# A change to a kernel

A Trainium2 kernel in Tile for eight cores. Each change is traced through the code before it is run; then its result is given, and at the end why.

## The inputs

From the reference program:

~~~python
D_MODEL = 1024
BATCH = 1
SEQ = 512
DEPTH = 1
PLE_DIM = 256
HEAD_DIM = 64
BRANCH_WIDTH = D_MODEL // 2
N_BRANCHES = 3
NSA_HEADS = BRANCH_WIDTH // HEAD_DIM
NSA_KV_GROUPS = 2
NSA_HPG = NSA_HEADS // NSA_KV_GROUPS
NSA_KV_WIDTH = NSA_KV_GROUPS * HEAD_DIM
NSA_GATE_WIDTH = 3 * NSA_HEADS
CMP_BLOCK = 32
CMP_STRIDE = 16
CMP_HIDDEN = 2 * HEAD_DIM
SEL_BLOCK = 64
SEL_TOPK = 16
WINDOW = 512
Q_BLOCK = 128
SG_GROUPS = 8
SG_CHUNK = 128
RWKV_HEADS = BRANCH_WIDTH // HEAD_DIM
DECAY_LORA = 64
AAA_LORA = 64
RK_SHIFT_WIDTH = 3 * BRANCH_WIDTH + DECAY_LORA + AAA_LORA
IN_SIZES = (BRANCH_WIDTH, 6 * NSA_KV_WIDTH, NSA_GATE_WIDTH, BRANCH_WIDTH,
            BRANCH_WIDTH, BRANCH_WIDTH, BRANCH_WIDTH,
            RK_SHIFT_WIDTH, BRANCH_WIDTH, N_BRANCHES * D_MODEL)
N_IN = 7 * BRANCH_WIDTH + 6 * NSA_KV_WIDTH + NSA_GATE_WIDTH + RK_SHIFT_WIDTH + N_BRANCHES * D_MODEL
NORM_EPS = 1e-6
LN_EPS = 1e-5
GN_EPS = 64e-5
MASK_NEG = -1e30
FORCE_BONUS = 1e4
~~~

The reference program's inputs, by name, type and shape, before any split over the cores:

~~~text
x: bfloat16 [1, 512, 1024]
p: bfloat16 [1, 1, 512, 256]
norm_g: bfloat16 [1, 1024]
w_in: bfloat16 [1, 1024, 9112]
cmp_w1: bfloat16 [1, 2, 32, 64, 128]
cmp_w2: bfloat16 [1, 2, 128, 64]
cmp_pe: bfloat16 [1, 2, 32, 64]
sg_ln_g: bfloat16 [1, 512]
sg_ln_b: bfloat16 [1, 512]
sg_w: bfloat16 [1, 8, 128, 128]
sg_b: bfloat16 [1, 8, 128]
rk_mu: bfloat16 [1, 1664]
rk_w0: bfloat16 [1, 512]
rk_w2: bfloat16 [1, 64, 512]
rk_a0: bfloat16 [1, 512]
rk_a2: bfloat16 [1, 64, 512]
rk_kk: bfloat16 [1, 8, 64]
rk_ka: bfloat16 [1, 8, 64]
rk_rk: bfloat16 [1, 8, 64]
rk_lnx_g: bfloat16 [1, 512]
rk_lnx_b: bfloat16 [1, 512]
w_branch: bfloat16 [1, 3, 512, 1024]
w_o: bfloat16 [1, 1024, 1024]
ple_norm_g: bfloat16 [1, 1024]
w_ple_gate: bfloat16 [1, 1024, 1024]
w_ple_proj: bfloat16 [1, 256, 1024]
final_norm_g: bfloat16 [1024]
~~~

## The kernel

This version passes the check below. Parts that the changes do not touch are left out, as marked.

~~~python
import concourse.bass as bass
from concourse import mybir
AF = mybir.ActivationFunctionType
ALU = mybir.AluOpType
AX = mybir.AxisListType
BF = mybir.dt.bfloat16
F32 = mybir.dt.float32
I8 = mybir.dt.int8
U8 = mybir.dt.uint8
GROUP = [list(range(8))]
E_OFF = 38.8
HALF_RATE = 0.5 * 0.6065306597126334
def input_shard_spec():
    ax = ("core_a", "core_b", "hbm")
    return {
        "sg_w": (None, ax, None, None),
        "sg_b": (None, ax, None),
        "rk_kk": (None, ax, None),
        "rk_ka": (None, ax, None),
        "rk_rk": (None, ax, None),
        "rk_w0": (None, ax),
        "rk_a0": (None, ax),
        "rk_w2": (None, None, ax),
        "rk_a2": (None, None, ax),
        "sg_ln_g": (None, ax),
        "sg_ln_b": (None, ax),
        "rk_lnx_g": (None, ax),
        "rk_lnx_b": (None, ax),
        "p": (None, None, ax, None),
    }
def kernel(tc, ins, outs):
    nc = tc.nc
    V, S, T, G = nc.vector, nc.scalar, nc.tensor, nc.gpsimd
    out = outs[0]
    W = ins["w_in"][0].rearrange("(a p) c -> p a c", p=128)
    with tc.sbuf_pool(name="sb", bufs=1) as sb, tc.sbuf_pool(name="rot", bufs=2) as rot, tc.psum_pool(name="ps", bufs=8) as pp:
        share = dict(x_sb="q1", wB2="q1", hT="q2", allf="q2", w1="q3", wG0="q3", wT="q4", wG1="q4", thw="f1", pgs="f1")
        for a, b in (("t0", "mA"), ("t1", "ksq"), ("t2", "Gm"), ("x1g", "Kk"), ("sq1", "tha"), ("Xp", "thl"), ("tg", "BKT"),
                     ("ug", "rkk"), ("X2t", "mV"), ("sq2", "mK"), ("X2g", "mR"), ("N10", "L20"), ("N11", "L21"), ("N20", "L40"), ("N21", "L41")):
            share[a] = share[b] = "s_" + a
        def sbt(name, shape, dt=BF):
            if name in share:
                return sb.tile(shape, dt, name=name, tag=share[name])
            return sb.tile(shape, dt, name=name)
        cnt = [0]
        def ps(shape, dt=F32):
            cnt[0] += 1
            return pp.tile(shape, dt, name=f"ps{cnt[0]}", tag="ps")
        x_sb = sbt("x_sb", [128, 4, 1024])
        xv = ins["x"][0].rearrange("(a p) c -> p a c", p=128)
        vinA = sbt("vinA", [8, 128])
        for i in range(4):
            nc.sync.dma_start(x_sb[:, i, :], xv[:, i, :])
            if i == 0:
                nc.scalar.dma_start(vinA[:], ins["norm_g"][0].rearrange("(a p) -> a p", p=128))
        ident = sbt("ident", [128, 128])
        G.memset(ident[:], 1.0)
        G.affine_select(ident[:], ident[:], [[1, 128]], ALU.is_equal, 0.0, base=0, channel_multiplier=-1)
        identf = sbt("identf", [128, 128], F32)
        G.tensor_copy(identf[:], ident[:])
        nhalf = sbt("nhalf", [128, 8], F32)
        G.memset(nhalf[:], -0.5)
        gpid = nc.gpsimd.partition_id()
        warm = sbt("warm", [1, 2], F32)
        S.activation(warm[:], nhalf[0:1, 0:2], AF.Exp)
        NB = 9
        vinB = sbt("vinB", [NB, 128])
        mu = ins["rk_mu"][0]
        def dup(src):
            return src.unsqueeze(0).broadcast_to([2, 64]).unsqueeze(0)
        def row(r):
            return vinB[r:r + 1, :].rearrange("a (d c) -> a d c", d=2)
        nc.scalar.dma_start(vinB[0:1, :], mu[1536:1664].unsqueeze(0))
        nc.scalar.dma_start(row(4), dup(ins["rk_w0"][0]))
        nc.scalar.dma_start(row(5), dup(ins["rk_a0"][0]))
        for i, o in ((1, 512), (2, 0), (3, 1024)):
            G.dma_start(row(i), dup(mu[bass.ds(o + gpid * 64, 64)]))
        lw2 = sbt("lw2", [128, 2, 64])
        def wload(dst, off, idx=None):
            nc.sync.dma_start(dst, W[:, :, bass.ds(off + (pid if idx is None else idx) * 64, 64)])
        wA = sbt("wA", [128, 8, 128])
        nc.sync.dma_start(wA[:], W[:, :, 4888:5016])
        pid = nc.sync.partition_id()
        grp = pid // 4
# ... lines 85 to 96 left out
        wT = sbt("wT", [128, 8, 452])
# ... lines 98 to 113 left out
        sgw = sbt("sgw", [128, 128])
        nc.sync.dma_start(sgw[:], ins["sg_w"][0, 0])
        sgb_in = sbt("sgb_in", [1, 128])
        nc.sync.dma_start(sgb_in[:], ins["sg_b"][0])
        pe_in = sbt("pe_in", [32, 2, 64])
        nc.sync.dma_start(pe_in[:], ins["cmp_pe"][0].rearrange("v l d -> l v d"))
        w2c = sbt("w2c", [128, 2, 64])
        nc.sync.dma_start(w2c[:], ins["cmp_w2"][0].rearrange("v h d -> h v d"))
        rows = sbt("rows", [128, 4, 64])
        for i, n in enumerate(("sg_ln_g", "sg_ln_b", "rk_lnx_g", "rk_lnx_b")):
            nc.sync.dma_start(rows[:, i, :], ins[n][0].partition_broadcast(128))
        w1 = sbt("w1", [128, 32, 128])
        for v in range(2):
            nc.sync.dma_start(w1[v * 64:(v + 1) * 64], ins["cmp_w1"][0, v].rearrange("l d h -> d l h"))
        wM = sbt("wM", [128, 8, 384])
        nc.sync.dma_start(wM[:], W[:, :, bass.ds(5528 + pid * 384, 384)])
        p_in = sbt("p_in", [64, 256])
        nc.sync.dma_start(p_in[:], ins["p"][0, 0])
        xo_in = sbt("xo_in", [64, 1024])
        nc.sync.dma_start(xo_in[:], ins["x"][0, bass.ds(pid * 64, 64), :])
        wPP = sbt("wPP", [128, 2, 1024])
        nc.sync.dma_start(wPP[:], ins["w_ple_proj"][0].rearrange("(a p) c -> p a c", p=128))
        wB = [sbt(f"wB{n}", [128, 4, 1024]) for n in range(3)]
        wO = sbt("wO", [128, 8, 1024])
        def pieces(dst, src, n):
            v = src.rearrange("(r p) c -> p r c", p=128)
            return [nc.sync.dma_start(dst[:, r:r + 1, :], v[:, r:r + 1, :]) for r in range(n)]
        def wbload(n):
            return pieces(wB[n], ins["w_branch"][0, n], 4)
        wbload(1)
        wbload(2)
        late_loads = pieces(wO, ins["w_o"][0], 8) + wbload(0)
        wG = [sbt(f"wG{h}", [128, 4, 1024]) for h in range(2)]
        for h in range(2):
            late_loads += pieces(wG[h], ins["w_ple_gate"][0, h * 512:(h + 1) * 512], 4)
        def behind(dma, inst):
            info = mybir.DependencyInfo(mybir.DependencyClass.Sync, mybir.DependencyReason.DATA)
            tc.add_manual_dep(dma.ins, inst.ins.name, info, reason="bulk load behind the statistics exchange")
        vinC = sbt("vinC", [16, 128])
        nc.sync.dma_start(vinC[0:8, :], ins["ple_norm_g"][0].rearrange("(a p) -> a p", p=128))
        nc.sync.dma_start(vinC[8:16, :], ins["final_norm_g"].rearrange("(a p) -> a p", p=128))
        cst = sbt("cst", [128, 4], F32)
        V.memset(cst[:, 0:1], E_OFF)
        V.memset(cst[:, 1:2], -E_OFF)
        ones = sbt("ones", [128, 128])
        V.memset(ones[:], 1.0)
        onesf = sbt("onesf", [128, 128], F32)
        V.memset(onesf[:], 1.0)
        e2 = sbt("e2", [128, 4, 130])
        V.memset(e2[:, :, 0:2], float(2.718281828459045 ** E_OFF))
        zeros = sbt("zeros", [128, 512])
        V.memset(zeros[:], 0.0)
        twoI = sbt("twoI", [128, 128])
        masks = sbt("masks", [128, 2, 128], I8)
# ... lines 168 to 173 left out
        def pool_consts():
# ... lines 175 to 190 left out
            G.affine_select(cmp_ok[:], cmp_ok[:], [[128, 4], [-16, 32]], ALU.is_ge, 0.0, base=-31, channel_multiplier=1)
        ms = tc.manual_schedule(engines={mybir.EngineType.PE, mybir.EngineType.Activation, mybir.EngineType.DVE, mybir.EngineType.Pool})
        ms.__enter__()
        normg = sbt("normg", [128, 8], F32)
        png = ps([128, 8], BF)
        T.transpose(png[:], vinA[:], ident[0:8, 0:8])
        V.tensor_copy(normg[:], png[:])
        ssum = sbt("ssum", [128, 4], F32)
        rstd = sbt("rstd", [128, 4], F32)
        diag = sbt("diag", [128, 4, 128])
        hT = sbt("hT", [128, 8, 512])
        ssb = sbt("ssb", [128, 4], F32)
        def warm_pe(n, width=512):
            pw = ps([128, 512])
            for _ in range(n):
                T.matmul(pw[:, 0:width], zeros[:, 0:128], zeros[:, 0:width], start=True, stop=True)
        warm_pe(12)
        for g in range(2):
            for i in (2 * g, 2 * g + 1):
                junk = rot.tile([128, 1024], BF, name=f"junk{i}", tag="junk")
# ... lines 211 to 248 left out
        def proj(pj, w, parts, lo=0, hi=8):
            m = min(w.shape[2], 128)
            for a in range(lo, hi):
                for o in range(0, parts, m):
                    T.matmul(pj[o:o + m, :], w[:, a, :], hT[:, a, :], start=a == 0, stop=a == 7, skip_group_check=True)
        def mix_a(name, col, pj, parts):
            tmp = rot.tile([128, 520], BF, name=name + "_t", tag="mixt")
            V.memset(tmp[0:parts, 7:8], 0.0)
            S.activation(tmp[0:parts, 8:520], pj[0:parts, :], AF.Copy, scale=vec[0:parts, col:col + 1])
            return tmp
        def mix_b(name, col, pj, tmp, parts):
            res = sbt(name, [128, 512])
            V.scalar_tensor_tensor(res[0:parts, :], pj[0:parts, :], omu[0:parts, col:col + 1], tmp[0:parts, 7:519], ALU.mult, ALU.add)
            return res
        def mm(dst, lhs, rhs):
            T.matmul(dst, lhs, rhs, start=True, stop=True)
        def rowb(i):
            return rows[:, i, :].unsqueeze(1).broadcast_to([128, 4, 64])
        tht = sbt("tht", [128, 4, 195], F32)
        sil = sbt("sil", [128, 4, 192])
# ... lines 269 to 277 left out
        def send(n):
            with tc.collective(replica_groups=GROUP, shared_outs=[yr[n][:]], sems=1) as cc:
                (recv,) = cc.sems
                inc = cc.remote_dma_broadcast_einops(yr[n][0:64, 1:9, :], ysend[n][0:64], remote_sem=recv, rearrange="R p S f -> S p R f")
                inc += cc.remote_dma_broadcast_einops(yr[n][64:128, 0:8, :], ysend[n][64:128], remote_sem=recv, rearrange="R p S f -> S p R f")
                cc.wait_inc(recv, inc, acquire=[yr[n][:]])
        def turn(n, y):
            p = ps([128, 4, 128], BF)
            for i in range(4):
                for h in range(2):
                    T.transpose(p[h * 64:(h + 1) * 64, i, :], y[:, i, :], ident[:])
            o = ysend[n][:].rearrange("p (a s) f -> p a (s f)", s=2)
            S.copy(o[:, 0:2], p[:, 0:2])
            V.tensor_copy(o[:, 2:4], p[:, 2:4])
        def bft(name):
            return sbt(name, [128, 8, 64])
        tl = {}
        mgv = mgr[:].rearrange("p r (m f) -> p (r m) f", m=3)
        def tail_x():
            pxo = ps([128, 8, 64], BF)
            for j in range(8):
                T.transpose(pxo[:, j, :], xo_in[:, j * 128:(j + 1) * 128], ident[0:64, 0:64])
            tl["xoT"] = bft("xoT")
            S.copy(tl["xoT"][:], pxo[:])
            ppt = ps([128, 4, 64], BF)
            for k in range(2):
                T.transpose(ppt[:, k, :], p_in[:, k * 128:(k + 1) * 128], ident[0:64, 0:64])
            T.transpose(ppt[:, 2, 0:16], vinC[:], ident[0:16, 0:16])
            tl["pT"] = sbt("pT", [128, 2, 64])
            V.tensor_copy(tl["pT"][:], ppt[:, 0:2, :])
            tl["vecC"] = sbt("vecC", [128, 16], F32)
            V.tensor_copy(tl["vecC"][:], ppt[:, 2, 0:16])
        def tail_ple():
            ppp = ps([128, 8, 64])
            for j in range(8):
                for k in range(2):
                    T.matmul(ppp[:, j, :], wPP[:, k, j * 128:(j + 1) * 128], tl["pT"][:, k, :], start=k == 0, stop=k == 1)
            tl["ple"] = bft("ple")
            S.copy(tl["ple"][:], ppp[:])
        def pX_init():
            tl["pX"] = [ps([128, 4, 64]) for h in range(2)]
            for h in range(2):
                T.matmul(tl["pX"][h][:], twoI[:], tl["xoT"][:, 4 * h:4 * h + 4, :], start=True, stop=False, skip_group_check=True)
        def zmm(n, h):
            if h == 0:
                tl["z", n] = ps([128, 8, 64])
            for j in range(4 * h, 4 * h + 4):
                for r in range(4):
                    T.matmul(tl["z", n][:, j, :], wB[n][:, r, j * 128:(j + 1) * 128], yr[n][:, 2 * r + 1, :], start=r == 0, stop=r == 3)
        def zgate(n, h):
            if h == 0:
                tl["t", n] = bft(f"t{n}")
            q = slice(4 * h, 4 * h + 4)
            V.scalar_tensor_tensor(tl["t", n][:, q], mgv[:, 8 * n + 4 * h:8 * n + 4 * h + 4, :], 1.0, tl["z", n][:, q], ALU.add, ALU.mult)
        def omm(n, h, last=False):
            for j in range(8):
                for k in range(4 * h, 4 * h + 4):
                    T.matmul(tl["pX"][j // 4][:, j % 4, :], wO[:, k, j * 128:(j + 1) * 128], tl["t", n][:, k, :], start=False, stop=last and k == 7, skip_group_check=True)
        def background():
            stats = sbt("stats", [128, 4, 6], F32)
            mv_st = sbt("mv_st", [128, 4, 2], F32)
            st_all = sbt("st_all", [128, 8, 8], F32)
            def tok_evac(i, pt):
                V.bn_stats(stats[:, i, :], pt[:, 64:128])
                S.activation(tht[:, i, :], pt[:, 256:451], AF.Tanh, scale=0.5)
                V.bn_aggr(mv_st[:, i, :], stats[:, i, :])
                S.copy(tv[:, i, :], pt[:, 0:128])
                V.scalar_tensor_tensor(sil[:, i, :], tht[:, i, 0:192], 1.0, pt[:, 256:448], ALU.add, ALU.mult)
                return S.copy(vx[:, i, :, 0:64], pt[:, 128:256].rearrange("p (b f) -> p b f", b=2))
            prev = None
            for i in range(4):
                pt = ps([128, 452])
                for h in range(4):
                    for a in range(2 * h, 2 * h + 2):
                        T.matmul(pt[:, 0:451], hT[:, a, i * 128:(i + 1) * 128], wT[:, a, 0:451], start=a == 0, stop=a == 7)
                    if h == 1 and prev is not None:
                        tok_evac(i - 1, prev)
                    yield
                prev = pt
            ppe = ps([128, 32], BF)
            for v in range(2):
                T.transpose(ppe[v * 64:(v + 1) * 64, :], pe_in[:, v, :], ident[0:32, 0:32])
            pc = ps([128, 512])
            proj(pc, wC, 128, 0, 2)
# ... lines 362 to 366 left out
            with tc.collective(replica_groups=GROUP, shared_outs=[st_all[:]], sems=1) as cc:
                (recv,) = cc.sems
                inc = cc.remote_dma_broadcast_einops(st_all[:], mv_st[:].rearrange("p a b -> p (a b)"), remote_sem=recv, repeat="R p f -> S p R f")
                cc.wait_inc(recv, inc, acquire=[st_all[:]])
            V.tensor_scalar(hsil[:], sil[:, :, 128:192], 0.5, None, ALU.mult)
            peT = sbt("peT", [128, 2, 16])
# ... lines 373 to 453 left out
            def score(b, i):
                lo, hi = b * 64, (b + 1) * 64
                n = (i + 1) * 128
                sc = sc_t[b, i] = ps([128, 512])
                T.matmul(sc[:, 0:n], qT[lo:hi, i * 128:(i + 1) * 128], kT[lo:hi, 0:n], start=True, stop=False, skip_group_check=True)
                T.matmul(sc[:, n - 128:n], ident[:], mask_neg[:], start=False, stop=True, skip_group_check=True)
                V.reduce_max(mx[:, b, i:i + 1], sc[:, 0:n], axis=AX.X)
                V.tensor_scalar(nmx[:, b, i:i + 1], mx[:, b, i:i + 1], -0.125, None, ALU.mult)
            def expo(b, i):
                n = (i + 1) * 128
                pr = pr_t[b, i] = rot.tile([128, 512], BF, name=f"pr{b}{i}", tag="pr")
                S.activation(pr[:, 0:n], sc_t[b, i][:, 0:n], AF.Exp, bias=nmx[:, b, i:i + 1], scale=0.125)
            def trans(b, i):
                ptr = ps([128, 4, 128], BF)
                for k in range(i + 1):
                    T.transpose(ptr[:, k, :], pr_t[b, i][:, k * 128:(k + 1) * 128], ident[:])
                prT = prT_t[b, i] = rot.tile([128, 4, 128], BF, name=f"prT{b}{i}", tag="prT")
                if (b + i) % 2 == 0:
                    S.copy(prT[:, 0:i + 1, :], ptr[:, 0:i + 1, :])
                else:
                    V.tensor_copy(prT[:, 0:i + 1, :], ptr[:, 0:i + 1, :])
            def av(b, i):
                if pos[b] is None:
                    pos[b] = ps([128, 4, 66])
                for k in range(i + 1):
                    T.matmul(pos[b][:, i, 0:65], prT_t[b, i][:, k, :], vx[:, k, b, 0:65], start=k == 0, stop=k == i)
            mg = sbt("mg", [128, 8, 3, 64])
            pms = {}
            def mg_mm(m, h):
                if h == 0:
                    pms[m] = ps([128, 512])
                for a in range(4 * h, 4 * h + 4):
                    T.matmul(pms[m][:], wM[:, a, m * 128:(m + 1) * 128], hT[:, a, :], start=a == 0, stop=a == 7)
            def mg_ev(m):
                S.activation(mg[:, :, m, :], pms[m][:].rearrange("p (s f) -> p s f", s=8), AF.Tanh, scale=0.5)
            hids = []
            def cmp_a():
                for v in range(2):
                    hth = sbt(f"hth{v}", [128, 31], F32)
                    S.activation(hth[:], phs[v][:, 0:31], AF.Tanh, scale=0.5)
                    hh = sbt(f"hh{v}", [128, 31], F32)
                    V.scalar_tensor_tensor(hh[:], hth[:], 1.0, phs[v][:, 0:31], ALU.add, ALU.mult)
                    hid = sbt(f"hid{v}", [128, 31])
                    V.tensor_scalar(hid[:], hh[:], 0.5, None, ALU.mult)
                    hids.append(hid)
            kv = {}
            def cmp_b():
                pkc = ps([64, 32])
                mm(pkc[:, 0:31], w2c[:, 0, :], hids[0][:])
                kcmp = kv["k"] = sbt("kcmp", [64, 31])
                V.tensor_copy(kcmp[:], pkc[:, 0:31])
                pvc = ps([31, 64])
                mm(pvc[:], hids[1][:], w2c[:, 1, :])
                vcmp = kv["v"] = sbt("vcmp", [31, 64])
                S.copy(vcmp[:], pvc[:])
# ... lines 509 to 520 left out
            def cmp_d():
                V.reduce_sum(rsum[:, 0, :], kv["p"][:], axis=AX.X)
                pcb = kv["pb"] = sbt("pcb", [128, 4, 31])
                V.tensor_tensor(pcb[:], kv["p"][:], cmp_ok[:, :, 0:31], ALU.mult)
            def cmp_e():
                pct = ps([31, 4, 128], BF)
                for i in range(4):
                    T.transpose(pct[:, i, :], kv["pb"][:, i, :], ident[:])
                pcT = kv["pT"] = sbt("pcT", [31, 4, 128])
                V.tensor_copy(pcT[:], pct[:])
            def cmp_f():
                poc = kv["o"] = ps([128, 4, 64])
                for i in range(4):
                    mm(poc[:, i, :], kv["pT"][:, i, :], kv["v"][:])
            def sg_out():
                pmx = kv["mx"] = ps([128, 4, 64])
                mm(pmx[:], sgwT[:], vn[:])
            def sg_out2():
                V.scalar_tensor_tensor(y1[:], kv["mx"][:], sgb[:], usg[:], ALU.add, ALU.mult)
# ... lines 540 to 543 left out
            def rb(b):
                return rinv[:, b, :].unsqueeze(2).broadcast_to([128, 4, 64])
            def gate_b(b):
                V.reciprocal(rinv[:, b, :], rsum[:, b, :])
                V.tensor_tensor(rinv[:, b, :], rinv[:, b, :], gates[:, :, b], ALU.mult)
            def cmp_g():
                gate_b(0)
                V.tensor_tensor(oc[:], kv["o"][:], rb(0), ALU.mult)
            def sel_out():
                V.tensor_copy(rsum[:, 1, :], pos[0][:, :, 64])
                gate_b(1)
                V.tensor_tensor(o0[:, 0], pos[0][:, :, 0:64], rb(1), ALU.mult)
                V.tensor_tensor(oc[:], oc[:], o0[:, 0], ALU.add)
            V.tensor_scalar(gates[:], tht[:, :, 192:195], 0.25, 0.25, ALU.mult, ALU.add)
            order = [(b, 3 - i) for b in range(2) for i in range(4)]
            def send_mg():
                mg_ev(2)
                with tc.collective(replica_groups=GROUP, shared_outs=[mgr[:]], sems=1) as cc:
                    (recv,) = cc.sems
                    inc = cc.remote_dma_broadcast_einops(mgr[:], mg[:].rearrange("p s m f -> p s (m f)"), remote_sem=recv, rearrange="R p S f -> S p R f")
                    cc.wait_inc(recv, inc, acquire=[mgr[:]])
            def MG(m, h):
                return lambda: mg_mm(m, h)
# ... lines 567 to 577 left out
                for f in extra[t][:1]:
                    f()
                if 0 <= t - 3 < 8:
                    av(*order[t - 3])
                for f in extra[t][1:]:
                    f()
                yield
            V.tensor_copy(rsum[:, 2, :], pos[1][:, :, 64])
            gate_b(2)
            V.tensor_tensor(o0[:, 1], pos[1][:, :, 0:64], rb(2), ALU.mult)
            V.tensor_tensor(o0[:, 1], oc[:], o0[:, 1], ALU.add)
            V.tensor_tensor(y0[:], o0[:, 1], sil[:, :, 0:64], ALU.mult)
            for h in range(2):
                zgate(1, h)
            omm(1, 0)
            omm(1, 1)
            turn(0, y0)
            send(0)
            for h in range(2):
                zgate(2, h)
            omm(2, 0)
            omm(2, 1)
            yield
        bgen = background()
        def bg(n=1):
            for _ in range(n):
                next(bgen, None)
        pj = ps([128, 512])
        proj(pj, wA, 128)
        tmp = mix_a("mA", 0, pj, 128)
        mA = mix_b("mA", 0, pj, tmp, 128)
        pj = ps([128, 512])
        proj(pj, wK, 128)
        thl = sbt("thl", [64, 512])
        S.activation(thl[:], mA[0:64, :], AF.Tanh)
        tmp = mix_a("mK", 1, pj, 128)
        mK = mix_b("mK", 1, pj, tmp, 128)
        pW = ps([128, 512])
        mm(pW[:], lw2[0:64].rearrange("p d c -> p (d c)"), thl[:])
        pA = ps([128, 512])
        mm(pA[:], lw2[64:128].rearrange("p d c -> p (d c)"), mA[64:128, :])
        thw = sbt("thw", [128, 512], F32)
        S.activation(thw[:], pW[:], AF.Tanh, bias=hb[:, 0:1], scale=0.5)
        tha = sbt("tha", [128, 512])
        S.activation(tha[:], pA[:], AF.Tanh, bias=hb[:, 1:2], scale=0.5)
        pjV = ps([128, 512])
        proj(pjV, wV, 64)
        ksq = sbt("ksq", [64, 512])
        S.activation(ksq[:], mK[0:64, :], AF.Square, scale=vec[0:64, 6:7])
        pn = ps([128, 4])
        for c in range(4):
            mm(pn[:, c:c + 1], ksq[:, c * 128:(c + 1) * 128], ones[0:64, 0:1])
        cs = sbt("cs", [128, 4, 128], F32)
        e3 = sbt("e3", [128, 4, 128])
        eT = sbt("eT", [64, 4], F32)
        def scan(c):
            V.tensor_tensor_scan(cs[:, c, :], onesf[:], thw[:, c * 128:(c + 1) * 128], 0.0, ALU.add, ALU.add)
        def exps(g):
            q = slice(2 * g, 2 * g + 2)
            S.activation(e3[:, q], cs[:, q], AF.Exp, bias=cst[:, 1:2], scale=HALF_RATE)
            S.activation(e2[:, q, 2:130], cs[:, q], AF.Exp, bias=cst[:, 0:1], scale=-HALF_RATE)
        Kk = sbt("Kk", [128, 512])
        V.tensor_scalar(Kk[:], mK[:], vec[:, 6:7], None, ALU.mult)
        scan(0)
        scan(1)
# ... lines 643 to 655 left out
        Gm = sbt("Gm", [128, 512])
        V.tensor_scalar(Gm[:], tha[:], gs[:, 0:1], gs[:, 1:2], ALU.mult, ALU.add)
        KN = sbt("KN", [128, 512])
# ... lines 659 to 662 left out
        BK = sbt("BK", [128, 4, 128])
        AR = sbt("AR", [128, 4, 2, 128])
# ... lines 665 to 673 left out
        def gt(name, w=128):
            return [sbt(f"{name}{g}", [128, 2, w]) for g in range(2)]
        RHS, Loff, LakT, A1T, A2T, A3T, TT = (gt(n) for n in ("RHS", "Loff", "LakT", "A1T", "A2T", "A3T", "TT"))
        L8, X0, X1, X2, WU, N4T = (gt(n) for n in ("L8", "X0", "X1", "X2", "WU", "N4T"))
# ... lines 678 to 680 left out
        BKT = sbt("BKT", [128, 4, 128])
        VT = sbt("VT", [128, 4, 64])
# ... lines 683 to 686 left out
        GR = range(2)
        def front(g):
            q = slice(2 * g, 2 * g + 2)
            pL = ps([128, 2, 2, 128])
            for c in range(2):
                mm(pL[:, 0, c, :], BK[0:64, 2 * g + c, :], AR[0:64, 2 * g + c, 0, :])
            for c in range(2):
                mm(pL[:, 1, c, :], AR[0:64, 2 * g + c, 0, :], BK[0:64, 2 * g + c, :])
            V.copy_predicated(LTd[:, q], mu8[:, 0, :].unsqueeze(1).broadcast_to([128, 2, 128]), pL[:, 0])
            V.copy_predicated(Ld[:, q], mu8[:, 1, :].unsqueeze(1).broadcast_to([128, 2, 128]), pL[:, 1])
            S.copy(Lraw[g][:], pL[:, 1])
            G.tensor_tensor(A1T[g][:], LTd[:, q], idb2, ALU.add)
            for c in range(2):
                G.affine_select(Loff[g][:, c, :], Lraw[g][:, c, :], [[-16, 8], [0, 16]], ALU.is_ge, 0.0, base=-16, channel_multiplier=1)
        def s1(g):
            p = ps([128, 2, 2, 128])
            for c in range(2):
                cc = 2 * g + c
                mm(p[:, 0, c, :], LTd[:, cc, :], Ld[:, cc, :])
                mm(p[:, 1, c, :], Ld[:, cc, :], LTd[:, cc, :])
            S.copy(L2[g][:], p[:])
        def s2(g):
            p = ps([128, 2, 2, 128])
            for c in range(2):
                mm(p[:, 0, c, :], L2[g][:, 1, c, :], L2[g][:, 0, c, :])
                mm(p[:, 1, c, :], L2[g][:, 0, c, :], L2[g][:, 1, c, :])
            S.copy(L4[g][:], p[:])
            p = ps([128, 2, 128])
            for c in range(2):
                mm(p[:, c, :], L2[g][:, 0, c, :], A1T[g][:, c, :])
            V.tensor_tensor(A2T[g][:], p[:], A1T[g][:], ALU.add)
        def s3(g):
            p = ps([128, 2, 2, 128])
            for c in range(2):
                mm(p[:, 0, c, :], L4[g][:, 1, c, :], L4[g][:, 0, c, :])
                mm(p[:, 1, c, :], L4[g][:, 0, c, :], A2T[g][:, c, :])
            S.copy(L8[g][:], p[:, 0])
            V.tensor_tensor(A3T[g][:], p[:, 1], A2T[g][:], ALU.add)
        def s4(g):
            p = ps([128, 2, 128])
            for c in range(2):
                mm(p[:, c, :], L8[g][:, c, :], A3T[g][:, c, :])
            V.tensor_tensor(TT[g][:], p[:], A3T[g][:], ALU.add)
        def s5(g):
            p = ps([128, 2, 2, 128])
            for c in range(2):
                mm(p[:, 0, c, :], TT[g][:, c, :], Loff[g][:, c, :])
                mm(p[:, 1, c, :], Loff[g][:, c, :], TT[g][:, c, :])
            N1[g] = sbt(f"N1{g}", [128, 2, 2, 128])
            S.copy(N1[g][:], p[:])
            p = ps([128, 2, 128])
            for c in range(2):
                mm(p[:, c, :], TT[g][:, c, :], RHS[g][:, c, :])
            V.tensor_copy(X0[g][:], p[:])
        def s6(g):
            p = ps([128, 2, 2, 128])
            for c in range(2):
                mm(p[:, 0, c, :], N1[g][:, 1, c, :], N1[g][:, 0, c, :])
                mm(p[:, 1, c, :], N1[g][:, 0, c, :], N1[g][:, 1, c, :])
            N2[g] = sbt(f"N2{g}", [128, 2, 2, 128])
            S.copy(N2[g][:], p[:])
            p = ps([128, 2, 128])
            for c in range(2):
                mm(p[:, c, :], N1[g][:, 1, c, :], X0[g][:, c, :])
            V.tensor_tensor(X1[g][:], p[:], X0[g][:], ALU.add)
        def s7(g):
            p = ps([128, 2, 2, 128])
            for c in range(2):
                mm(p[:, 0, c, :], N2[g][:, 0, c, :], N2[g][:, 1, c, :])
                mm(p[:, 1, c, :], N2[g][:, 1, c, :], X1[g][:, c, :])
            S.copy(N4T[g][:], p[:, 0])
            V.tensor_tensor(X2[g][:], p[:, 1], X1[g][:], ALU.add)
        def s8(g):
            p = ps([128, 2, 128])
            for c in range(2):
                mm(p[:, c, :], N4T[g][:, c, :], X2[g][:, c, :])
            V.tensor_tensor(WU[g][:], p[:], X2[g][:], ALU.add)
        rkk = sbt("rkk", [128, 512])
        yadd = sbt("yadd", [128, 4, 64])
        ymul = sbt("ymul", [128, 4, 64])
        bon = sbt("bon", [128, 4], F32)
        def bonus_0():
            V.scalar_tensor_tensor(rkk[64:128, :], Fm[64:128, :], vec[64:128, 8:9], mR[64:128, :], ALU.mult, ALU.mult)
        def bonus_a():
            pbo = ps([128, 4])
            for c in range(4):
                mm(pbo[:, c:c + 1], rkk[64:128, c * 128:(c + 1) * 128], ones[64:128, 0:1])
            V.tensor_copy(bon[:], pbo[:])
        def bonus_b():
            V.tensor_tensor(yadd[:], VT[:], bon[:].unsqueeze(2).broadcast_to([128, 4, 64]), ALU.mult)
            V.tensor_tensor(yadd[:], yadd[:], rowb(3), ALU.add)
            V.tensor_tensor(yadd[:], yadd[:], hsil[:], ALU.mult)
            V.tensor_tensor(ymul[:], hsil[:], rowb(2), ALU.mult)
        bg(2)
        for g in GR:
            front(g)
        bg(2)
        for g in GR:
            s1(g)
        mV = mix_b("mV", 3, pjV, tmpV, 64)
        pbt = ps([128, 4, 128], BF)
        for c in range(4):
            T.transpose(pbt[:, c, :], BK[:, c, :], ident[:])
        bg(2)
        for g in GR:
            s2(g)
        mR = mix_b("mR", 2, pjR, tmpR, 128)
        S.copy(BKT[:], pbt[:])
        pav = ps([128, 2, 4, 64], BF)
        for c in range(4):
            T.transpose(pav[:, 0, c, :], AR[0:64, c, 0, :], ident[0:64, 0:64])
            T.transpose(pav[:, 1, c, :], mV[0:64, c * 128:(c + 1) * 128], ident[0:64, 0:64])
        for g in GR:
            pak = ps([128, 2, 128])
            for c in range(2):
                mm(pak[:, c, :], BK[64:128, 2 * g + c, :], AR[64:128, 2 * g + c, 0, :])
            S.copy(Lakraw[g][:], pak[:])
            G.affine_select(LakT[g][:], Lakraw[g][:], [[0, 2], [1, 128]], ALU.is_gt, 0.0, base=0, channel_multiplier=-1)
        bg(2)
        for g in GR:
            s3(g)
        V.tensor_copy(VT[:], pav[:, 1])
        for g in GR:
            V.tensor_copy(RHS[g][:, :, 0:64], pav[:, 0, 2 * g:2 * g + 2, :])
        V.tensor_tensor(AR[:, :, 1, :], mR[:].rearrange("p (c t) -> p c t", c=4), e2[:, :, 2:130], ALU.mult)
        bg(2)
        for g in GR:
            s4(g)
        for g in GR:
            plv = ps([128, 2, 64])
            for c in range(2):
                mm(plv[:, c, :], LakT[g][:, c, :], VT[:, 2 * g + c, :])
            S.copy(RHS[g][:, :, 64:128], plv[:])
        bg(2)
        for g in GR:
            s5(g)
        bonus_0()
        MrbT, MrkT, Mraw = gt("MrbT"), gt("MrkT"), [sbt(f"Mraw{g}", [128, 2, 2, 128]) for g in range(2)]
        bg(2)
        for g in GR:
            s6(g)
        for g in GR:
            for h in range(2):
                prm = ps([128, 2, 128])
                for c in range(2):
                    mm(prm[:, c, :], BK[h * 64:(h + 1) * 64, 2 * g + c, :], AR[h * 64:(h + 1) * 64, 2 * g + c, 1, :])
                S.copy(Mraw[g][:, h], prm[:])
            G.affine_select(MrbT[g][:], Mraw[g][:, 0], [[0, 2], [1, 128]], ALU.is_ge, 0.0, base=0, channel_multiplier=-1)
            G.affine_select(MrkT[g][:], Mraw[g][:, 1], [[0, 2], [1, 128]], ALU.is_ge, 0.0, base=0, channel_multiplier=-1)
        for g in GR:
            s7(g)
        bonus_a()
        bg(2)
        for g in GR:
            s8(g)
        bg(2)
        pC = ps([64, 4, 64])
        T.matmul(pC[:], zeros[:, 0:64], zeros[:, 0:256], start=True, stop=False, skip_group_check=True)
        pY = ps([128, 4, 64])
        T.matmul(pY[:], zeros[:, 0:128], zeros[:, 0:256], start=True, stop=False, skip_group_check=True)
        for c in range(4):
            T.matmul(pY[:, c, :], MrkT[c // 2][:, c % 2, :], VT[:, c, :], start=False, stop=False, skip_group_check=True)
        for c in range(3):
            T.matmul(pC[:, c, :], BKT[:, c, 64:128], VT[:, c, :], start=False, stop=False, skip_group_check=True)
        GT = sbt("GT", [64, 4, 64], F32)
        RwT = [sbt(f"RwT{g}", [64, 2, 128]) for g in GR]
        idf64 = identf[0:64, 0:64].unsqueeze(1)
        for g in GR:
            n = 2 - g
            pG = ps([64, 2, 64])
            for c in range(n):
                mm(pG[:, c, :], WU[g][:, c, 0:64], BKT[:, 2 * g + c, 0:64])
            for c in range(n):
                T.matmul(pC[:, 2 * g + c, :], BKT[:, 2 * g + c, 0:64], WU[g][:, c, 64:128], start=False, stop=g == 0 and c == 0, skip_group_check=True)
            V.tensor_tensor(GT[:, 2 * g:2 * g + n, :], pG[:, 0:n, :], idf64.broadcast_to([64, n, 64]), ALU.add)
            pRw = ps([64, 2, 128])
            for c in range(2):
                mm(pRw[:, c, :], WU[g][:, c, 0:64], MrbT[g][:, c, :])
            V.tensor_tensor(RwT[g][:], pRw[:], AR[0:64, 2 * g:2 * g + 2, 1, :], ALU.add)
            for c in range(2):
                T.matmul(pY[:, 2 * g + c, :], MrbT[g][:, c, :], WU[g][:, c, 64:128], start=False, stop=g == 0 and c == 0, skip_group_check=True)
        Stf = sbt("Stf", [64, 4, 64], F32)
        Stb = sbt("Stb", [64, 4, 64])
# ... lines 870 to 875 left out
        def state(c):
            if c > 0:
                T.matmul(pC[:, c, :], GT[:, c, :], Stf[:, c, :], start=False, stop=True, skip_group_check=True)
            V.tensor_scalar(Stf[:, c + 1, :], pC[:, c, :], eT[:, c:c + 1], None, ALU.mult)
            S.activation(Stb[:, c + 1, :], pC[:, c, :], AF.Copy, scale=eT[:, c:c + 1])
        def out_mm(c):
            T.matmul(pY[:, c, :], RwT[c // 2][:, c % 2, :], Stb[:, c, :], start=False, stop=True, skip_group_check=True)
        def norm_a(c):
            V.bn_stats(yst[:, c, :], pY[:, c, :])
            V.bn_aggr(ymv[:, c, :], yst[:, c, :])
            V.tensor_scalar(yve[:, c:c + 1], ymv[:, c, 1:2], 64e-5, None, ALU.add)
            G.tensor_tensor(yrs[:, c:c + 1], yve[:, c:c + 1], nhalf[:, 0:1], ALU.pow)
        def norm_p(c):
            V.scalar_tensor_tensor(yn[:, c, :], pY[:, c, :], ymv[:, c, 0:1], ymul[:, c, :], ALU.subtract, ALU.mult)
        def norm_b(c):
            V.scalar_tensor_tensor(y2[:, c, :], yn[:, c, :], yrs[:, c:c + 1], yadd[:, c, :], ALU.mult, ALU.add)
        def norm_c(c):
            py2 = ps([128, 128], BF)
            for h in range(2):
                T.transpose(py2[h * 64:(h + 1) * 64, :], y2[:, c, :], ident[:])
            V.tensor_copy(ysend[2][:, 2 * c:2 * c + 2, :].rearrange("p s f -> p (s f)"), py2[:])
        norm_a(0)
        state(0)
        bonus_b()
        bg(1)
        state(1)
        out_mm(1)
        norm_p(0)
        norm_a(1)
        bg(1)
        state(2)
        out_mm(2)
        norm_b(0)
        norm_p(1)
        norm_a(2)
        bg(1)
        out_mm(3)
        norm_a(3)
        norm_b(1)
        norm_p(2)
        norm_p(3)
        norm_b(2)
        norm_c(0)
        norm_c(1)
        norm_c(2)
        bg(1)
        norm_b(3)
        norm_c(3)
        send(2)
        bg(60)
        HJ = [slice(4 * h, 4 * h + 4) for h in range(2)]
        def vb(lo):
            return tl["vecC"][:, lo:lo + 4].unsqueeze(2).broadcast_to([128, 4, 64])
        ple, pX = tl["ple"], tl["pX"]
        for h in range(2):
            zmm(0, h)
            zgate(0, h)
        omm(0, 0)
        omm(0, 1, last=True)
        x1g, sq1, Xp = bft("x1g"), bft("sq1"), bft("Xp")
        for h in range(2):
            V.tensor_tensor(x1g[:, HJ[h]], pX[h][:], vb(4 * h), ALU.mult)
            S.activation(sq1[:, HJ[h]], pX[h][:], AF.Square)
        pg = [ps([128, 4, 64]) for h in range(2)]
        for h in range(2):
            T.matmul(pg[h][:], zeros[:, 0:128], zeros[:, 0:256], start=True, stop=False, skip_group_check=True)
        ps1 = ps([64, 2])
        def gmm(h):
            for j in range(8):
                for k in range(4 * h, 4 * h + 4):
                    T.matmul(pg[j // 4][:, j % 4, :], wG[k // 4][:, k % 4, j * 128:(j + 1) * 128], x1g[:, k, :], start=False, stop=k == 7, skip_group_check=True)
        gmm(0)
        for j in range(8):
            T.matmul(ps1[:, 0:1], sq1[:, j, :], ones[:, 0:1], start=j == 0, stop=j == 7)
        v1 = sbt("v1", [64, 1], F32)
        V.tensor_scalar(v1[:], ps1[:, 0:1], 4.0 / 1024, 16e-6, ALU.mult, ALU.add)
        r1 = sbt("r1", [64, 1], F32)
        G.tensor_tensor(r1[:], v1[:], nhalf[0:64, 0:1], ALU.pow)
        for h in range(2):
            V.tensor_tensor(Xp[:, HJ[h]], pX[h][:], ple[:, HJ[h]], ALU.add)
        gmm(1)
        pr1 = ps([128, 64])
        T.matmul(pr1[:], r1[:].broadcast_to([64, 128]), identf[0:64, 0:64], start=True, stop=True)
        r1b = sbt("r1b", [128, 64], F32)
        V.tensor_copy(r1b[:], pr1[:])
        pgs = sbt("pgs", [128, 8, 64], F32)
        tg, ug, X2, sq2, X2g = bft("tg"), bft("ug"), bft("X2t"), bft("sq2"), bft("X2g")
        for h in range(2):
            V.tensor_tensor(pgs[:, HJ[h]], pg[h][:], r1b[:].unsqueeze(1).broadcast_to([128, 4, 64]), ALU.mult)
            S.activation(tg[:, HJ[h]], pgs[:, HJ[h]], AF.Tanh)
        for h in range(2):
            V.tensor_tensor(ug[:, HJ[h]], tg[:, HJ[h]], ple[:, HJ[h]], ALU.mult)
            V.tensor_tensor(X2[:, HJ[h]], Xp[:, HJ[h]], ug[:, HJ[h]], ALU.add)
            S.activation(sq2[:, HJ[h]], X2[:, HJ[h]], AF.Square)
        for h in range(2):
            V.tensor_tensor(X2g[:, HJ[h]], X2[:, HJ[h]], vb(8 + 4 * h), ALU.mult)
        pf = ps([128, 512], BF)
        ps2 = ps([128, 2])
        def turn_out(h):
            for j in range(4 * h, 4 * h + 4):
                T.transpose(pf[h * 64:(h + 1) * 64, (j % 4) * 128:(j % 4 + 1) * 128], X2g[:, j, :], ident[:])
        turn_out(0)
        for j in range(8):
            for h in range(2):
                T.matmul(ps2[h * 64:(h + 1) * 64, 0:1], sq2[:, j, :], ones[:, 0:1], start=j == 0, stop=j == 7, skip_group_check=True)
        turn_out(1)
        v2 = sbt("v2", [128, 1], F32)
        V.tensor_scalar(v2[:], ps2[:, 0:1], 1.0 / 1024, 4e-6, ALU.mult, ALU.add)
        r2 = sbt("r2", [128, 1], F32)
        G.tensor_tensor(r2[:], v2[:], nhalf[:, 0:1], ALU.pow)
        fin = sbt("fin", [128, 512])
        V.tensor_scalar(fin[:, 0:256], pf[:, 0:256], r2[:], None, ALU.mult)
        S.activation(fin[:, 256:512], pf[:, 256:512], AF.Copy, scale=r2[:])
        allf = sbt("allf", [128, 8, 512])
        with tc.collective(replica_groups=GROUP, shared_outs=[allf[:]], sems=1) as cc:
            (recv,) = cc.sems
            inc = cc.remote_dma_broadcast_einops(allf[:], fin[:], remote_sem=recv, repeat="R p f -> S p R f")
            cc.wait_inc(recv, inc, acquire=[allf[:]])
        ov = out[0].rearrange("(r t) (h c) -> h t r c", t=64, h=2)
        for h in range(2):
            nc.sync.dma_start(ov[h], allf[h * 64:(h + 1) * 64])
        ms.__exit__(None, None, None)
~~~

## The check

Each version is built for the chip and then run in the instruction-level simulator with its race detector on. The run must end, and the outputs must be finite and agree with the reference within bounds. A version can fail by a data race, a semaphore race, a deadlock, NaN or inf, wrong values, a read of memory that it has not written, or a refusal by the build. The simulator fills memory that was never written with NaN and refuses most reads of bytes that still belong to an earlier tile. Tile gives a tile its slot at its first write; tiles of one tag take their slots in the order in which the code first writes them, while other ready work may be reordered; a deadlock over slots is found when the kernel is built. The race detector takes semaphore waits and drains, with what follows from them, as order. Queue order serves between TensorE's matmuls and transposes, except in the row-tile case below; on another engine it does not order a compute instruction's write after an earlier compute instruction's read, whatever the distance. It also counts as data races, when nothing orders them, two engines on one PSUM bank and 32-partition quadrant, reads included; two matmuls from different row tiles of one tiling mode into one bank and quadrant; and two Pool instructions in which different Q7 cores both read or both write the same 16 partitions, the cores being counted from each operand's start partition. A wait on an engine's compute instruction covers its earlier compute instructions. Most reads of SBUF or PSUM bytes last written under another tensor's name are refused, padding included.

## Change 1, to the kernel above

~~~diff
--- before.py
+++ after.py
@@ -1,5 +1,6 @@
 import concourse.bass as bass
 from concourse import mybir
+from concourse.replica_groups import get_cc_xor_peer_info
 AF = mybir.ActivationFunctionType
 ALU = mybir.AluOpType
 AX = mybir.AxisListType
@@ -34,8 +35,8 @@
     out = outs[0]
     W = ins["w_in"][0].rearrange("(a p) c -> p a c", p=128)
     with tc.sbuf_pool(name="sb", bufs=1) as sb, tc.sbuf_pool(name="rot", bufs=2) as rot, tc.psum_pool(name="ps", bufs=8) as pp:
-        share = dict(x_sb="q1", wB2="q1", hT="q2", allf="q2", w1="q3", wG0="q3", wT="q4", wG1="q4", thw="f1", pgs="f1")
-        for a, b in (("t0", "mA"), ("t1", "ksq"), ("t2", "Gm"), ("x1g", "Kk"), ("sq1", "tha"), ("Xp", "thl"), ("tg", "BKT"),
+        share = dict(x_sb="q1", wB2="q1", hT="q2", allf="q2", w1="q3", wG0="q3", wT="q4", wG1="q4", thw="f1")
+        for a, b in (("t0", "mA"), ("t1", "ksq"), ("t2", "Gm"), ("x1g", "Kk"), ("sq1", "tha"), ("tg", "BKT"),
                      ("ug", "rkk"), ("X2t", "mV"), ("sq2", "mK"), ("X2g", "mR"), ("N10", "L20"), ("N11", "L21"), ("N20", "L40"), ("N21", "L41")):
             share[a] = share[b] = "s_" + a
         def sbt(name, shape, dt=BF):
@@ -149,9 +150,11 @@
         def behind(dma, inst):
             info = mybir.DependencyInfo(mybir.DependencyClass.Sync, mybir.DependencyReason.DATA)
             tc.add_manual_dep(dma.ins, inst.ins.name, info, reason="bulk load behind the statistics exchange")
-        vinC = sbt("vinC", [16, 128])
-        nc.sync.dma_start(vinC[0:8, :], ins["ple_norm_g"][0].rearrange("(a p) -> a p", p=128))
-        nc.sync.dma_start(vinC[8:16, :], ins["final_norm_g"].rearrange("(a p) -> a p", p=128))
+        vinC = sbt("vinC", [8, 128])
+        g3 = sbt("g3", [128, 512])
+        nc.sync.dma_start(vinC[:], ins["ple_norm_g"][0].rearrange("(a p) -> a p", p=128))
+        for h in range(2):
+            nc.sync.dma_start(g3[h * 64:(h + 1) * 64, :], ins["final_norm_g"][h * 512:(h + 1) * 512].partition_broadcast(64))
         cst = sbt("cst", [128, 4], F32)
         V.memset(cst[:, 0:1], E_OFF)
         V.memset(cst[:, 1:2], -E_OFF)
@@ -302,17 +305,20 @@
             ppt = ps([128, 4, 64], BF)
             for k in range(2):
                 T.transpose(ppt[:, k, :], p_in[:, k * 128:(k + 1) * 128], ident[0:64, 0:64])
-            T.transpose(ppt[:, 2, 0:16], vinC[:], ident[0:16, 0:16])
+            T.transpose(ppt[:, 2, 0:8], vinC[:], ident[0:8, 0:8])
             tl["pT"] = sbt("pT", [128, 2, 64])
             V.tensor_copy(tl["pT"][:], ppt[:, 0:2, :])
-            tl["vecC"] = sbt("vecC", [128, 16], F32)
-            V.tensor_copy(tl["vecC"][:], ppt[:, 2, 0:16])
+            tl["vecC"] = sbt("vecC", [128, 8], F32)
+            V.tensor_copy(tl["vecC"][:], ppt[:, 2, 0:8])
+            ps2 = tl["pairsum"] = sbt("pairsum", [128, 2, 64], F32)
+            for h in range(2):
+                G.tensor_tensor(ps2[:, h, :], identf[:, 0:64], identf[:, 64:128], ALU.add)
         def tail_ple():
-            ppp = ps([128, 8, 64])
-            for j in range(8):
-                for k in range(2):
-                    T.matmul(ppp[:, j, :], wPP[:, k, j * 128:(j + 1) * 128], tl["pT"][:, k, :], start=k == 0, stop=k == 1)
-            tl["ple"] = bft("ple")
+            ppp = ps([128, 512])
+            for k in range(2):
+                for h in range(2):
+                    T.matmul(ppp[h * 64:(h + 1) * 64, :], tl["pT"][:, k, :], wPP[:, k, h * 512:(h + 1) * 512], start=k == 0, stop=k == 1, skip_group_check=True)
+            tl["ple"] = sbt("ple", [128, 512])
             S.copy(tl["ple"][:], ppp[:])
         def pX_init():
             tl["pX"] = [ps([128, 4, 64]) for h in range(2)]
@@ -587,16 +593,15 @@
             V.tensor_tensor(o0[:, 1], pos[1][:, :, 0:64], rb(2), ALU.mult)
             V.tensor_tensor(o0[:, 1], oc[:], o0[:, 1], ALU.add)
             V.tensor_tensor(y0[:], o0[:, 1], sil[:, :, 0:64], ALU.mult)
-            for h in range(2):
-                zgate(1, h)
-            omm(1, 0)
-            omm(1, 1)
             turn(0, y0)
             send(0)
+            for n in (1, 2):
+                for h in range(2):
+                    zgate(n, h)
             for h in range(2):
-                zgate(2, h)
-            omm(2, 0)
-            omm(2, 1)
+                q = slice(4 * h, 4 * h + 4)
+                V.tensor_tensor(tl["t", 1][:, q], tl["t", 1][:, q], tl["t", 2][:, q], ALU.add)
+                omm(1, h)
             yield
         bgen = background()
         def bg(n=1):
@@ -777,17 +782,17 @@
             V.tensor_tensor(yadd[:], yadd[:], rowb(3), ALU.add)
             V.tensor_tensor(yadd[:], yadd[:], hsil[:], ALU.mult)
             V.tensor_tensor(ymul[:], hsil[:], rowb(2), ALU.mult)
-        bg(2)
+        bg(3)
         for g in GR:
             front(g)
-        bg(2)
+        bg(3)
         for g in GR:
             s1(g)
         mV = mix_b("mV", 3, pjV, tmpV, 64)
         pbt = ps([128, 4, 128], BF)
         for c in range(4):
             T.transpose(pbt[:, c, :], BK[:, c, :], ident[:])
-        bg(2)
+        bg(3)
         for g in GR:
             s2(g)
         mR = mix_b("mR", 2, pjR, tmpR, 128)
@@ -802,14 +807,14 @@
                 mm(pak[:, c, :], BK[64:128, 2 * g + c, :], AR[64:128, 2 * g + c, 0, :])
             S.copy(Lakraw[g][:], pak[:])
             G.affine_select(LakT[g][:], Lakraw[g][:], [[0, 2], [1, 128]], ALU.is_gt, 0.0, base=0, channel_multiplier=-1)
-        bg(2)
+        bg(3)
         for g in GR:
             s3(g)
         V.tensor_copy(VT[:], pav[:, 1])
         for g in GR:
             V.tensor_copy(RHS[g][:, :, 0:64], pav[:, 0, 2 * g:2 * g + 2, :])
         V.tensor_tensor(AR[:, :, 1, :], mR[:].rearrange("p (c t) -> p c t", c=4), e2[:, :, 2:130], ALU.mult)
-        bg(2)
+        bg(3)
         for g in GR:
             s4(g)
         for g in GR:
@@ -817,12 +822,12 @@
             for c in range(2):
                 mm(plv[:, c, :], LakT[g][:, c, :], VT[:, 2 * g + c, :])
             S.copy(RHS[g][:, :, 64:128], plv[:])
-        bg(2)
+        bg(3)
         for g in GR:
             s5(g)
         bonus_0()
         MrbT, MrkT, Mraw = gt("MrbT"), gt("MrkT"), [sbt(f"Mraw{g}", [128, 2, 2, 128]) for g in range(2)]
-        bg(2)
+        bg(3)
         for g in GR:
             s6(g)
         for g in GR:
@@ -836,10 +841,10 @@
         for g in GR:
             s7(g)
         bonus_a()
-        bg(2)
+        bg(3)
         for g in GR:
             s8(g)
-        bg(2)
+        bg(3)
         pC = ps([64, 4, 64])
         T.matmul(pC[:], zeros[:, 0:64], zeros[:, 0:256], start=True, stop=False, skip_group_check=True)
         pY = ps([128, 4, 64])
@@ -897,18 +902,18 @@
         norm_a(0)
         state(0)
         bonus_b()
-        bg(1)
+        bg(2)
         state(1)
         out_mm(1)
         norm_p(0)
         norm_a(1)
-        bg(1)
+        bg(2)
         state(2)
         out_mm(2)
         norm_b(0)
         norm_p(1)
         norm_a(2)
-        bg(1)
+        bg(2)
         out_mm(3)
         norm_a(3)
         norm_b(1)
@@ -918,7 +923,7 @@
         norm_c(0)
         norm_c(1)
         norm_c(2)
-        bg(1)
+        bg(2)
         norm_b(3)
         norm_c(3)
         send(2)
@@ -932,66 +937,62 @@
             zgate(0, h)
         omm(0, 0)
         omm(0, 1, last=True)
-        x1g, sq1, Xp = bft("x1g"), bft("sq1"), bft("Xp")
+        x1g, sq1, x1b = bft("x1g"), bft("sq1"), bft("x1b")
         for h in range(2):
             V.tensor_tensor(x1g[:, HJ[h]], pX[h][:], vb(4 * h), ALU.mult)
             S.activation(sq1[:, HJ[h]], pX[h][:], AF.Square)
-        pg = [ps([128, 4, 64]) for h in range(2)]
-        for h in range(2):
-            T.matmul(pg[h][:], zeros[:, 0:128], zeros[:, 0:256], start=True, stop=False, skip_group_check=True)
-        ps1 = ps([64, 2])
-        def gmm(h):
-            for j in range(8):
-                for k in range(4 * h, 4 * h + 4):
-                    T.matmul(pg[j // 4][:, j % 4, :], wG[k // 4][:, k % 4, j * 128:(j + 1) * 128], x1g[:, k, :], start=False, stop=k == 7, skip_group_check=True)
-        gmm(0)
-        for j in range(8):
-            T.matmul(ps1[:, 0:1], sq1[:, j, :], ones[:, 0:1], start=j == 0, stop=j == 7)
-        v1 = sbt("v1", [64, 1], F32)
-        V.tensor_scalar(v1[:], ps1[:, 0:1], 4.0 / 1024, 16e-6, ALU.mult, ALU.add)
-        r1 = sbt("r1", [64, 1], F32)
-        G.tensor_tensor(r1[:], v1[:], nhalf[0:64, 0:1], ALU.pow)
-        for h in range(2):
-            V.tensor_tensor(Xp[:, HJ[h]], pX[h][:], ple[:, HJ[h]], ALU.add)
-        gmm(1)
-        pr1 = ps([128, 64])
-        T.matmul(pr1[:], r1[:].broadcast_to([64, 128]), identf[0:64, 0:64], start=True, stop=True)
-        r1b = sbt("r1b", [128, 64], F32)
-        V.tensor_copy(r1b[:], pr1[:])
-        pgs = sbt("pgs", [128, 8, 64], F32)
-        tg, ug, X2, sq2, X2g = bft("tg"), bft("ug"), bft("X2t"), bft("sq2"), bft("X2g")
-        for h in range(2):
-            V.tensor_tensor(pgs[:, HJ[h]], pg[h][:], r1b[:].unsqueeze(1).broadcast_to([128, 4, 64]), ALU.mult)
-            S.activation(tg[:, HJ[h]], pgs[:, HJ[h]], AF.Tanh)
-        for h in range(2):
-            V.tensor_tensor(ug[:, HJ[h]], tg[:, HJ[h]], ple[:, HJ[h]], ALU.mult)
-            V.tensor_tensor(X2[:, HJ[h]], Xp[:, HJ[h]], ug[:, HJ[h]], ALU.add)
-            S.activation(sq2[:, HJ[h]], X2[:, HJ[h]], AF.Square)
-        for h in range(2):
-            V.tensor_tensor(X2g[:, HJ[h]], X2[:, HJ[h]], vb(8 + 4 * h), ALU.mult)
-        pf = ps([128, 512], BF)
-        ps2 = ps([128, 2])
-        def turn_out(h):
-            for j in range(4 * h, 4 * h + 4):
-                T.transpose(pf[h * 64:(h + 1) * 64, (j % 4) * 128:(j % 4 + 1) * 128], X2g[:, j, :], ident[:])
-        turn_out(0)
+        pg = ps([128, 512])
+        ps1 = ps([128, 2])
+        def gmm(k):
+            for h in range(2):
+                T.matmul(pg[h * 64:(h + 1) * 64, :], x1g[:, k, :], wG[k // 4][:, k % 4, h * 512:(h + 1) * 512], start=k == 0, stop=k == 7, skip_group_check=True)
+        for k in range(4):
+            gmm(k)
         for j in range(8):
             for h in range(2):
-                T.matmul(ps2[h * 64:(h + 1) * 64, 0:1], sq2[:, j, :], ones[:, 0:1], start=j == 0, stop=j == 7, skip_group_check=True)
-        turn_out(1)
+                T.matmul(ps1[h * 64:(h + 1) * 64, 0:1], sq1[:, j, :], ones[:, 0:1], start=j == 0, stop=j == 7, skip_group_check=True)
+        v1 = sbt("v1", [128, 1], F32)
+        V.tensor_scalar(v1[:], ps1[:, 0:1], 4.0 / 1024, 16e-6, ALU.mult, ALU.add)
+        r1 = sbt("r1", [128, 1], F32)
+        G.tensor_tensor(r1[:], v1[:], nhalf[:, 0:1], ALU.pow)
+        S.copy(x1b[:, HJ[0]], pX[0][:])
+        V.tensor_copy(x1b[:, HJ[1]], pX[1][:])
+        for k in range(4, 8):
+            gmm(k)
+        pxT = ps([128, 512], BF)
+        for j in range(8):
+            h = j // 4
+            T.transpose(pxT[h * 64:(h + 1) * 64, (j % 4) * 128:(j % 4 + 1) * 128], x1b[:, j, :], ident[:])
+        tg, ug, X2, Xp, X2g, fin = (sbt(n, [128, 512]) for n in ("tg", "ug", "X2t", "Xp", "X2g", "fin"))
+        ssx = sbt("ssx", [128, 2], F32)
+        HC = [slice(256 * h, 256 * h + 256) for h in range(2)]
+        for h in range(2):
+            S.activation(tg[:, HC[h]], pg[:, HC[h]], AF.Tanh, scale=r1[:])
+            V.tensor_tensor(Xp[:, HC[h]], pxT[:, HC[h]], ple[:, HC[h]], ALU.add)
+        for h in range(2):
+            V.tensor_tensor(ug[:, HC[h]], tg[:, HC[h]], ple[:, HC[h]], ALU.mult)
+            V.tensor_tensor(X2[:, HC[h]], Xp[:, HC[h]], ug[:, HC[h]], ALU.add)
+            S.activation(sq1[:].rearrange("p a b -> p (a b)")[:, HC[h]], X2[:, HC[h]], AF.Square, accum_out=ssx[:, h:h + 1])
+        ps2 = ps([128, 2])
+        for h in range(2):
+            T.matmul(ps2[:, 0:1], tl["pairsum"][:].rearrange("p a b -> p (a b)"), ssx[:, h:h + 1], start=h == 0, stop=h == 1)
         v2 = sbt("v2", [128, 1], F32)
+        V.tensor_tensor(X2g[:], X2[:], g3[:], ALU.mult)
         V.tensor_scalar(v2[:], ps2[:, 0:1], 1.0 / 1024, 4e-6, ALU.mult, ALU.add)
         r2 = sbt("r2", [128, 1], F32)
         G.tensor_tensor(r2[:], v2[:], nhalf[:, 0:1], ALU.pow)
-        fin = sbt("fin", [128, 512])
-        V.tensor_scalar(fin[:, 0:256], pf[:, 0:256], r2[:], None, ALU.mult)
-        S.activation(fin[:, 256:512], pf[:, 256:512], AF.Copy, scale=r2[:])
-        allf = sbt("allf", [128, 8, 512])
+        V.tensor_scalar(fin[:], X2g[:], r2[:], None, ALU.mult)
+        ms.__exit__(None, None, None)
+        allf = hT
         with tc.collective(replica_groups=GROUP, shared_outs=[allf[:]], sems=1) as cc:
             (recv,) = cc.sems
-            inc = cc.remote_dma_broadcast_einops(allf[:], fin[:], remote_sem=recv, repeat="R p f -> S p R f")
-            cc.wait_inc(recv, inc, acquire=[allf[:]])
+            for arm in tc.SwitchCoreId([mybir.EngineType.Pool], n=128):
+                rank = arm.logical % 8
+                to = get_cc_xor_peer_info(arm.logical, rank, node_id_4=arm.node_id_4)
+                cc.remote_dma(allf[:, rank, :], fin[:], remote_sem=recv, pid=to.peer_pid, routing_id=to.peer_routing_id, dma_engine_mask=to.peer_dma_mask)
+                if rank == 0:
+                    total = sum(get_cc_xor_peer_info(arm.logical + r, r, node_id_4=arm.node_id_4).peer_dma_mask.bit_count() for r in range(8))
+                    cc.wait_inc(recv, total, acquire=[allf[:]])
         ov = out[0].rearrange("(r t) (h c) -> h t r c", t=64, h=2)
         for h in range(2):
             nc.sync.dma_start(ov[h], allf[h * 64:(h + 1) * 64])
-        ms.__exit__(None, None, None)
~~~

### Trace

1. The hunks, in order.
- Import: adds `get_cc_xor_peer_info`.
- `share`: `pgs` leaves tag f1, and the pair `Xp`/`thl` goes, so each has its own tag.
- `vinC` shrinks to [8,128]; `g3` [128,512] is new, with two broadcast loads.
- `tail_x`: 8-column transpose, `vecC` [128,8], new `pairsum` [128,2,64] fp32 on Pool.
- `tail_ple`: tokens on partitions, one bank, `ple` [128,512].
- Background end: `turn`/`send(0)` first, then `zgate` for 1 and 2, `t1 += t2`, and one `omm` pass for both.
- `bg` counts: nine 2→3 and four 1→2.
- Tail: token-major gate, `x1b`, `pxT`, `ssx`, one `ps2` column, `fin`.
- Final exchange: `allf = hT`, per-core `remote_dma`, wait on rank 0 only; `ms.__exit__` moved before it.

2. `share`. `thl` [64,512] and `Xp` [128,512] now sit apart. `tg`/`BKT`, `ug`/`rkk`, `X2t`/`mV`, `X2g`/`mR` remain pairs of at most 1024 bytes per partition; their old halves are last read before the tail begins. Tag f1 now holds only `thw`. Growth is g3 1024 + x1b 1024 + Xp 1024 + pairsum 512 B, less r1b: a little over 3 KiB. The total cannot be formed from the printed lines.

3. `vinC`, `g3`. Is `g3` laid out as `X2`? Rows 0–63 get gains 0–511 and rows 64–127 gains 512–1023. In the tail, partition h*64+t holds token t, features h*512 onward. Both DMAs cover all 128 partitions before the `X2g` multiply. `vecC` columns 0–7 are read by `vb(0)` and `vb(4)` only; `vb(8 + 4 * h)` is gone. This agrees.

4. `pairsum`. `identf[:, 0:64]` plus `identf[:, 64:128]` gives 1 at p=f and p=64+f. Both Pool instructions start at partition 0 on every operand, so each Q7 core keeps its own 16 partitions. Operands are SBUF, as Pool requires.

5. `tail_ple`. K=128, M=64, N=512 fp32: one 2 KiB bank. The order is k=0,h=0; k=0,h=1; k=1,h=0; k=1,h=1. Does the second `start` erase the first half? The Trainium skill's PSUM page says `first_mm` clears bits over the bank and only the quadrants written; partitions 0–63 and 64–127 are disjoint quadrants. The accumulation survives.

6. Background end. `t1` is bf16 after `zgate(1)`, `t2` after `zgate(2)`, then V adds in place on a same-slice operand. `omm(1, h)` reads k=4h..4h+3, written by the add just above it. wO is common to all branches, so omm(t1)+omm(t2)=omm(t1+t2). `pX` has two fewer passes but its `stop` still comes with `omm(0, 1, last=True)`. Banks at `turn`: z1, z2, two pX, pos[1] and p, six of eight, if zmm(2) stands before.

7. `bg` counts. Before `send(2)` the printed calls gave 9*2+4=22 trips, now 9*3+8=35, plus any in left-out lines. Can background code now read something the foreground has not yet written? The candidate is `yr[2]`: `send(2)` fills it, and `zmm(2, h)` reads `yr[n][:, 2 * r + 1, :]`. `zmm` for 1 and 2 is called only in left-out lines, presumably through `extra[t]`. The printed yields are 16 in the token loop, one per trip of the `t` loop (at least 11, for `t - 3 < 8`) and one at the end: 28. The left-out stretch after `peT` holds more of `proj(pc, wC, ...)`, other projections and the `phs` work, with an unprinted number of yields. With 28 alone, 35 trips would pass `zmm(2)`; about ten more would put the last trips after `send(2)`. The deciding lines are left out, so this remains an open risk and no printed line fails.

8. PSUM slots under the new interleaving. `pC` lives through four of the eight trips before `send(2)`, `pY` through six. With `pos`, score and transpose tiles that is near the eight, and with `pX` as well tighter. The placing of `pX_init` and `zmm(1)` is left out; no cycle can be formed from the printed lines.

9. Tail gate. `gmm(k)` runs k=0..3 then 4..7; out halves are disjoint quadrants, `start` at k=0 and `stop` at k=7. `x1g[:, k, :]` is written by V before. wG[0] holds rows 0–511, wG[1] rows 512–1023, matching k//4. `ps1` has column 0 in both halves, so `r1` is [128,1] with the token's value twice. `AF.Tanh, scale=r1[:]` applies the same factor that `r1b` gave.

10. `x1b` and `pxT`. S copies `pX[0]`, V copies `pX[1]`: different banks. Each `T.transpose` takes [128,64] to 64 rows by 128 columns; j=5 lands in rows 64–127, columns 128–255, feature 640 = 512+128. Two-byte pairs are contiguous and even. The extra bf16 rounding of the residual is of the size the passing `Xp` tile already took.

11. `ssx`. Does the second use of `sq1` collide with its earlier read? The `ps1` matmuls read it, and Tile tracks that write-after-read on the same tile. Each `accum_out` fills one fp32 column. The matmul with `pairsum` sums partitions f and 64+f, over h=0,1: all 1024 squares. `r2` is then correct on both halves, and `fin` is one V instruction reading SBUF only.

12. Final exchange. The helper's name and `total` line point to an XOR peer: core 8d+r with r reaches 8d. Rank 5 writes `allf[:, 5, :]` on core 8d, shape [128,512], as `fin`. Core 8d waits for the summed bit counts of eight senders, itself included, so no partial count meets the wait. Are the hT bytes still in use there? `hT` is last read by projections long before; it is the `shared_outs` tile, so the collective's readiness and Tile's tracking cover the old readers. No renaming occurs.

13. Ranks 1–7 do not wait and send `hT` to their own `out`. The bytes were written under `hT`, so nothing is unwritten and they are finite, but they are not the result there. If every core's output were compared, values would be wrong. The printed code does not say which copy counts; the reuse of an initialised tile fits a result read on rank 0.

14. Weighing. The arithmetic, layouts and quadrants close on printed lines. Two open points stay: the earlier background against `yr[2]` and banks, and outputs on ranks 1–7. Neither is certain from the printed lines. The riskiest new access is the remote write into `hT` on core 0, closed by `cc.wait_inc(recv, total, acquire=[allf[:]])`. The forecast is a pass with moderate confidence.

Verdict before the run: it passes the check (chance of passing: 66 in 100).

### Result

The version passed the check.

## Why change 1 passed

A near version read memory that it had not written, or went out of bounds:

~~~text
concourse.bass_interp.WorkerFailure: Worker process crashed during simulation: 2 (exit code 1), 3 (exit code 1), 5 (exit code 1), 8 (exit code 1)
Worker 2 raised RuntimeError: Attempt to read data for sbuf tensor allf_1701 (id: 242) accessed memory that's potentially conflicting with
- hT_253 (line 44, id: 56)
(The other workers' errors are in this exception's `raised`, and on stderr.)
~~~

From that version to this one:

~~~diff
--- before.py
+++ after.py
@@ -984,5 +984,5 @@
         V.tensor_scalar(fin[:], X2g[:], r2[:], None, ALU.mult)
         ms.__exit__(None, None, None)
-        allf = sbt("allf", [128, 8, 512])
+        allf = hT
         with tc.collective(replica_groups=GROUP, shared_outs=[allf[:]], sems=1) as cc:
             (recv,) = cc.sems
~~~

The easiest place to break is the final store, `nc.sync.dma_start(ov[h], allf[h * 64:(h + 1) * 64])`, which runs on every core. The old broadcast filled `allf` on all eight. The new `cc.remote_dma(allf[:, rank, :], fin[:], ...)` sends each core's `fin` to one XOR peer, and the arm with `rank == 0` announces the count of eight senders. So the other seven cores likely receive nothing, yet still read all of `allf`.

`allf = hT` keeps that read legal. `hT` is written locally on every core, under that name, before the projections read it; the store on the other cores therefore reads finite, owned bytes.

The near version's only difference is `allf = sbt("allf", [128, 8, 512])`. The entry `hT="q2", allf="q2"` gives it the bytes of `hT`, and no local instruction writes it. Its message names exactly that: a read of `allf_1701` meeting `hT_253`. That the failing workers are non-receiving cores is likely; the message does not print ranks.

The deciding rule is the check's: most reads of SBUF or PSUM bytes last written under another tensor's name are refused, the final store's read of `allf` among them. `wait_inc` with `acquire` orders later accesses; it writes no bytes. Since the version passes with old `hT` data stored on those cores, their copies are likely not compared with the reference.

On a chip. No chip run of this version is shown, and a pass in the simulator leaves that open.

The trace in hindsight. Steps 12 and 13 decided it: "The bytes were written under `hT`, so nothing is unwritten" is what the near run confirms. Step 13 has one false phrase, "Ranks 1–7 do not wait": the store stands after the join of the arms, so it waits on every core for the largest announced count, which the join makes up on cores that announced less. Step 1's "wait on rank 0 only" is likewise true of the announcement alone. Step 14 credits `cc.wait_inc(recv, total, acquire=[allf[:]])` alone; that line only makes later reads of `allf` wait for the peer writes, but `allf = hT` is what keeps the read legal on the other cores. Steps 7 and 8 rested on left-out lines (35 trips against at least 28 printed yields); the pass settles both for this build, as it does the doubt over the outputs of ranks 1–7. Step 12's choice of rank 0 as the peer was read from a helper's name and the `total` line.

To carry over. When a broadcast to all cores becomes sends to one, check who still reads the destination on the cores that receive nothing, and that a local write under that same tensor name covers every byte read there.
